# A change to a kernel

A Trainium2 kernel in raw Bass. Each change is traced through the code before it is run; then its result is given, and at the end why.

## The inputs

From the reference program:

~~~python
D_MODEL = 1024
BATCH = 1
SEQ = 256
DEPTH = 1
FOURIER_GROUPS = 4
FOURIER_GROUP_DIM = 128
D_FOURIER = FOURIER_GROUPS * FOURIER_GROUP_DIM
D_CONV = D_MODEL
CONV_WIDTH = 3
N_BRANCHES = 2
D_IN_PROJ = D_FOURIER + 3 * D_CONV + N_BRANCHES * D_MODEL
N_EXPERTS = 16
EC_CAPACITY = 2
D_EXPERT = 2048
N_MOD = 6
RMS_EPS = 1e-6
PLE_DIM = 256
HEAD_DIM = 64
DIFF_HEADS = 4
DIFF_QK = 2 * HEAD_DIM
DIFF_V = 2 * HEAD_DIM
DIFF_WIDTH = DIFF_HEADS * DIFF_V
DIL_HEADS = 8
DIL_WIDTH = DIL_HEADS * HEAD_DIM
DIL_PATTERNS = ((128, 1), (512, 4), (2048, 16))
MIX_WIDTH = DIFF_WIDTH + DIL_WIDTH
Q_BLOCK = 128
NORM_EPS = 1e-6
MASK_VALUE = -1e30
IN_SPLIT_SIZES = (
    DIFF_HEADS * DIFF_QK,
    DIFF_HEADS * DIFF_QK,
    DIFF_WIDTH,
    DIL_WIDTH,
    DIL_WIDTH,
    DIL_WIDTH,
    MIX_WIDTH,
)
IN_WIDTH = sum(IN_SPLIT_SIZES)
IN_SPLIT_IDX = tuple(int(v) for v in np.cumsum(IN_SPLIT_SIZES)[:-1])
_drawn_inputs = setup_inputs
def setup_inputs(seed=0):
    out = dict(first_inputs(seed))
    for name, value in second_inputs(seed + 1).items():
        if name != "x":
            out[name + "_2"] = value
    return out
def setup_inputs(seed=0):
    import zlib
    import numpy as np
    out = dict(_drawn_inputs(seed))
    spreads = {}
    factors = {'b_ada': 2.724,
     'g_norm_mix': 6.513,
     'b_gate': 8.0,
     'g_norm_moe': 8.0,
     'b_router': 8.0,
     'g_final': 2.761,
     'mix_norm_g_2': 4.783,
     'diff_q_norm_g_2': 8.0,
     'diff_k_norm_g_2': 8.0,
     'lambda_q1_2': 4.313,
     'lambda_k1_2': 3.138,
     'lambda_k2_2': 2.794,
     'diff_sub_norm_g_2': 8.0,
     'dil_q_norm_g_2': 8.0,
     'dil_k_norm_g_2': 8.0,
     'ple_norm_g_2': 8.0}
    for name, (base, spread) in spreads.items():
        noise = np.random.default_rng([zlib.crc32(name.encode()), seed]).standard_normal(out[name].shape)
        drawn = base * np.exp(spread * noise) if base else spread * noise
        out[name] = __import__('jax').numpy.asarray(drawn.astype(out[name].dtype))
    for name, factor in factors.items():
        out[name] = (out[name] * factor).astype(out[name].dtype)
    return out
~~~

## The kernel

This version passes the check below. Parts that the changes do not touch are left out, as marked.

~~~python
from contextlib import ExitStack
import numpy as np
import concourse.bass as bass
from concourse import mybir
F32 = mybir.dt.float32
F32R = mybir.dt.float32r
ALU = mybir.AluOpType
ACT = mybir.ActivationFunctionType
AX = mybir.AxisListType
P = 128
SEQ, D = 256, 1024
TT = SEQ // P
KD = D // P
BANK = 512
DF = 512
FG = DF // P
NE, CAP, DE = 16, 32, 2048
SLOT = 2048
RING = 16
# ... lines 20 to 25 left out
HEAD_SLOTS = ADA0 + WIN + ADA1 + ADA2 + WF + WCO + WO
EXPERT_SLOTS = 24
HEAD_PARTS, HEAD_RING = 4, RING - 4
# ... lines 29 to 34 left out
def shape_constants():
# ... lines 36 to 41 left out
    slots = np.broadcast_to(np.arange(CAP) + 1, (P, CAP))
    small = np.concatenate([np.eye(P), slots], 1)
# ... lines 44 to 51 left out
    return {n: np.ascontiguousarray(v, dtype=np.float32) for n, v in
            dict(dft_seq=dft_seq, dft_group=dft_group, small=small, bias=bias).items()}
HEAD_UNITS = [("fourier_in", 2), ("v0", 2), ("seq01", 0), ("c0", 2), ("seq23", 0), ("v1", 2),
              ("group", 0), ("b0", 2), ("c1", 2), ("b1", 2), ("ga0", 2), ("ga1", 2), ("ya0", 1), ("ya1", 1),
              ("gb0", 2), ("gb1", 2), ("yb0", 2), ("yb1", 2)]
MIX_UNIT = len(HEAD_UNITS)
TAIL_UNITS = [("q_diff", 2), ("k_diff", 2), ("q_dil", 2), ("turn_k_diff", 0), ("turn_q_diff", 0), ("scale_row", 0), ("k_dil", 2),
              ("v_diff", 2), ("v_dil", 2), ("turn_w0", 0), ("turn_k_dil", 0), ("turn_q_dil", 0), ("turn_w1", 0), ("pv_diff", 0),
              ("z0", 2), ("turn_e0a", 0), ("turn_e0b", 0), ("pv_dil0", 0), ("z1", 2), ("turn_e1a", 0), ("turn_e1b", 0),
# ... lines 61 to 69 stand in the diff
WO_COLUMNS = (0, 2, 1, 3)
MIX_BANK = ((0, 2), (1, 3), (4, 5), (6, 7))
TURN_BANK = ((0, 0), (1, 1), (2, 2), (3, 0))
X_MIXED = 2 * WO
def build(nc, t, out):
    ctx = ExitStack()
    with ctx:
        def sem(name):
            return ctx.enter_context(nc.semaphore(name))
        BASE = 16512
        ring = nc.alloc_sbuf_tensor_at("ring", [P, RING, SLOT], F32, offset=BASE)
        ring_r = [nc.alloc_sbuf_tensor_at(f"ring_r{p}", [P, SLOT], F32R, offset=BASE + p * SLOT * 4) for p in range(RING)]
        psum = ctx.enter_context(nc.psum_tensor("psum", [P, 8, BANK], F32))
# ... lines 83 to 89 left out
        def shaped(ap, **dims):
            names = list(dims)
# ... lines 92 to 101 left out
        ones = own(P)
# ... lines 103 to 107 left out
        c_act = own(KD)
# ... lines 109 to 132 left out
        ht_hi, ht_lo = parts("ht_hi", ht_at, KD), parts("ht_lo", stage + 7688, KD)
# ... lines 134 to 138 left out
        st_hi, st_lo = parts("st_hi", stage + 3592, KD), parts("st_lo", xr_at, KD)
# ... lines 140 to 194 left out
        def bank(b, **dims):
            return shaped(psum[:, b, :], **dims) if dims else psum[:, b, :]
# ... lines 197 to 203 left out
        slot_used = sem("slot_used")
        memset_done = sem("memset_done")
        hi_ready, lo_ready = sem("hi_ready"), sem("lo_ready")
        out_half, gate_half = sem("out_first_half"), sem("gate_first_half")
        vec_turned, vec_ready = sem("vec_turned"), sem("vec_ready")
# ... lines 209 to 214 stand in the diff
        fm_hi_ready, st_hi_ready, st_ready, z_hi_ready, z_ready = (sem(n) for n in ("fm_hi_ready", "st_hi_ready", "st_ready", "z_hi_ready", "z_ready"))
        x_ready, zero_ready = sem("x_ready"), sem("zero_ready")
        shift_ready, base_done, base_ready = sem("shift_ready"), sem("base_done"), sem("base_ready")
        mix_done, x_turned, xt_act, xt_dve = (sem(n) for n in ("mix_done", "x_turned", "xt_act", "xt_dve"))
        slot_ready, taken = sem("slot_ready"), sem("taken")
        first_ready, second_ready = sem("first_ready"), sem("second_ready")
# ... lines 221 to 245 left out
        ada = [[rows_of(w_ada, (b * SLOT, (b + 1) * SLOT), k, 1) for k in range(KD)] for b in range(3)]
        head_stream = list(ada[0])
        first_slot = {f"ada0_{k}": k for k in range(KD)}
        for u, (name, _) in enumerate(HEAD_UNITS):
# ... lines 250 to 264 left out
        for name, _ in TAIL_UNITS:
# ... lines 266 to 285 left out
        def place(s):
            if s < HEAD_SLOTS:
                return head_position(s)
            if s < FIRST_TAIL:
                return expert_place(s - HEAD_SLOTS)
            return TAIL_START + (s - FIRST_TAIL) % TAIL_RING
# ... lines 292 to 297 left out
        def slot_in(s, **dims):
            return shaped(ring[:, place(s), :], **dims)
        def released(e):
            return max(b for b in range(0, e, 2) if expert_place(b) == expert_place(e)) + 2
        def arrived(eng, s):
            p, n = landing[s]
            eng.wait_ge(loaded[p], 16 * n)
# ... lines 305 to 322 left out
        def plan(units, tag):
            for u, (name, slots) in enumerate(units):
                if slots == 2 and name not in ROWS_UNITS:
                    ready_at[tag, u, 0] = (slot_used, first_slot[name] + 1)
# ... lines 327 to 329 left out
                if slots:
                    ready_at[tag, u, 1] = (slot_used, first_slot[name] + slots)
# ... lines 332 to 334 left out
        plan(HEAD_UNITS, "head")
        plan(TAIL_UNITS, "tail")
        def await_bank(eng, tag, u, j):
            s, n = ready_at[tag, u, j]
            eng.wait_ge(s, n)
        def reads_before(sems, u):
            return u // 2 + (1 if sems is free else 0)
        def await_read(eng, sems, u):
            for j in range(2):
                eng.wait_ge(sems[2 * (u % 2) + j], reads_before(sems, u) + 1)
# ... lines 345 to 350 stand in the diff
        def room(i, n=1):
            assert tail_room[i + n - 1] == tail_room[i] + n - 1
            return ring[:, tail_room[i]:tail_room[i] + n, :].rearrange("p a b -> p (a b)")
        bias = shaped(room(0, 3), t=TT, h=12, s=SEQ)
# ... lines 355 to 359 left out
        def _(sp):
            for s, src in enumerate(head_stream):
                if s == X_AFTER:
                    sp.dma_start(x, t["x"][0].rearrange("(t p) d -> p t d", p=P)).then_inc(x_loaded, 16)
                if s == first_slot["v0"]:
                    sp.dma_start(dfts, t["dft_seq"].rearrange("(t p) n -> p t n", p=P)).then_inc(dft_loaded, 16)
# ... lines 366 to 371 stand in the diff
                w = t[("w_gate_e", "w_up_e", "w_down_e")[j // 8]][0]
                w = w[bass.ds(2 * i + h, 1)]
                rows, k = (2 * P, 2) if j < 16 else (4 * P, 4)
                first = (j % 8) // 2 * rows
                src = w[:, first:first + rows, :].rearrange("e (p k) n -> p (e k) n", k=k)
                at = expert_place(e)
                to = extra[:, at - RING:at - RING + 2, :] if at >= RING else ring[:, at:at + 2, :]
                sp.dma_start(shaped(to.rearrange("p a b -> p (a b)"), k=k, n=src.shape[2]), src).then_inc(loaded[at], 16)
            def load_alone(i, e):
                h, j = divmod(e % (2 * EXPERT_SLOTS), EXPERT_SLOTS)
                at = expert_place(e)
                src = t["w_down_e"][0][bass.ds(2 * i + h, 1)][:, (j - 16) // 2 * 4 * P:((j - 16) // 2 + 1) * 4 * P, :]
                src = src.rearrange("e (p j k) n -> j p (e k) n", j=2, k=2)[e % 2]
                sp.dma_start(shaped(ring[:, at, :], k=2, n=D), src).then_inc(loaded[at], 16)
            def load_first(d):
# ... lines 387 to 392 stand in the diff
            for d in range(PAIRS, PAIRS + EXTRA):
                load_first(d)
            for used, d in ((2, 4), (2, 6), (4, 5), (4, 7)):
                sp.wait_ge(slot_used, HEAD_SLOTS - WO + used)
                load_first(d)
            for e in range(EXPERT_SLOTS - 4, EXPERT_SLOTS):
                sp.wait_ge(slot_used, HEAD_SLOTS + released(e - e % 2) + e % 2 - 1)
                load_alone(0, e)
            for e in range(EXPERT_SLOTS, 2 * EXPERT_SLOTS, 2):
                sp.wait_ge(slot_used, HEAD_SLOTS + released(e))
                load_pair(0, e)
            with sp.Fori(1, NE // 2 - 1) as i:
                for e in range(2 * EXPERT_SLOTS, 4 * EXPERT_SLOTS, 2):
                    sp.wait_ge(slot_used, 2 * EXPERT_SLOTS * i + (HEAD_SLOTS - 2 * EXPERT_SLOTS + released(e)))
                    load_pair(i, e)
            for e in range((NE - 2) * EXPERT_SLOTS, NE * EXPERT_SLOTS - 4, 2):
                sp.wait_ge(slot_used, HEAD_SLOTS + released(e))
                load_pair(NE // 2 - 1, e)
            for e in range(NE * EXPERT_SLOTS - 4, NE * EXPERT_SLOTS):
                sp.wait_ge(slot_used, HEAD_SLOTS + released(e - e % 2) + e % 2 - 1)
                load_alone(NE // 2 - 1, e)
            for n, src in enumerate(tail_stream):
                s = FIRST_TAIL + n
                sp.wait_ge(slot_used, FIRST_TAIL - TAIL_RING + n + 1 if n < TAIL_RING else s - TAIL_RING + 1)
                sp.dma_start(slot_in(s, k=src.shape[1], n=src.shape[2]), src).then_inc(loaded[place(s)], 16)
            for c in range(3):
                sp.wait_ge(out_ready, TT * (c + 1))
                cols = slice(c * HALF, (c + 1) * HALF)
                sp.dma_start(out[0, :, cols].rearrange("(t p) d -> p t d", p=P), x[:, :, cols]).then_inc(stored, 16)
            for tt in range(TT):
                sp.wait_ge(out_ready, TT * 3 + tt + 1)
                sp.dma_start(out[0, tt * P:(tt + 1) * P, 3 * HALF:], x[:, tt, 3 * HALF:]).then_inc(stored, 16)
            sp.wait_ge(stored, 16 * 5)
        @block.gpsimd
        def _(pool):
            nc.gpsimd.memset(ones, 1.0).then_inc(memset_done, 1)
# ... lines 429 to 458 left out
            pool.wait_ge(slot_used, HEAD_SLOTS + RING + 2 * EXTRA)
# ... lines 460 to 469 left out
            pool.wait_ge(slot_used, first_slot["q_diff"] + 1)
            pool.dma_start(bias, t["bias"].rearrange("(t p) h s -> p t h s", p=P)).then_inc(bias_loaded, 16)
        @block.tensor
        def _(pe):
            mm = nc.tensor.matmul
            def end_first(ins):
                ins.then_inc(first_ready, 1)
            def end_second(ins, slots):
                if slots:
                    ins.then_inc(slot_used, slots)
                else:
                    ins.then_inc(second_ready, 1)
            def split_product(to, left, right, start, stop):
                mm(to, left[0], right[0], start=start, stop=False)
                mm(to, left[0], right[1], start=False, stop=False)
                return mm(to, left[1], right[0], start=False, stop=stop)
            def split_slot(s, **dims):
                if s == first_slot["fourier_in"]:
                    pe.wait_ge(first_lo, 1)
# ... lines 489 to 502 stand in the diff
                    for k in range(KD):
                        if await_k and tt == 0:
                            await_k(k)
                        last = split_product(to(tt), [a[:, k, tt * P:(tt + 1) * P] for a in act_parts], [h[:, k, :] for h in w],
# ... lines 507 to 509 left out
                last.then_inc(slot_used, 1)
            def rows_product(s, u, await_k=None):
                for i in range(2):
                    columns_rows(s + i, lambda tt: bank(2 * (u % 2) + tt)[:, i * HALF:(i + 1) * HALF], (ht_hi, ht_lo),
                                 await_k if i == 0 else None, end_first if i else None)
# ... lines 515 to 518 left out
            def turn_norm(n, banks):
                if n == 0:
                    pe.wait_ge(xr_ready, 2)
                for q in range(4):
                    if n >= 3 and q % 2 == 0:
                        pe.wait_ge(x_ready, X_MIXED + (2 if n == 3 else 8) + q)
                    for c in range(2):
                        for tt in range(TT):
                            to = bank(banks[q], c=2, t=TT, m=P)[:, c, tt, :]
# ... lines 528 to 535 stand in the diff
                              start=(k == 0), stop=(k == KD - 1), tile_position=(0, 32 * g))
                last.then_inc(slot_used, 1)
            def turn_modulation(b, to):
                pe.wait_ge(mod_rows_ready, b + 1)
                for c in range(4):
                    rows = pairwise(mod_rows[b], c) if b else mod_rows[b][:, c * P:(c + 1) * P]
                    last = nc.tensor.transpose(bank(to, c=4, m=P)[:, c, :], rows, ident)
# ... lines 543 to 545 left out
            nc.tensor.transpose(psum[:, 7, 0:KD], vec1[C_C:C_C + KD, :], ident[0:KD, 0:KD]).then_inc(c_turned, 1)
            pe.wait_ge(c_ready, 1)
            for k in range(KD):
                if k == 3:
                    pe.wait_ge(vec_loaded, 16 * VEC_DMAS)
                    nc.tensor.transpose(psum[:, 7, P:2 * P], vec1, ident)
                    for j in range(2):
                        last = nc.tensor.transpose(psum[:, 7, 2 * P + 16 * j:2 * P + 16 * j + 12], pairwise(vec3[0:12, :], j), ident[0:12, 0:12])
                    last.then_inc(vec_turned, 1)
                if k == 6:
# ... lines 556 to 568 stand in the diff
                            pe.wait_ge(lo_ready, 1)
                        pe.wait_ge(free[k // 2], 1)
                    rows_product(first_slot[name], u, norm_part)
# ... lines 572 to 578 stand in the diff
                        await_read(pe, free, head_u["fourier_in"])
                    for j in range(2):
                        g = 2 * (name == "seq23") + j
                        for tt in range(TT):
                            last = mm(bank(2 * (u % 2) + j), u_rows[:, tt, g * P:(g + 1) * P], dfts[:, tt, :], start=(tt == 0), stop=(tt == 1))
                        end_first(last) if j == 0 else end_second(last, 0)
                elif name == "group":
                    await_read(pe, free, head_u["seq23"])
                    for j in range(2):
                        for c in range(2):
                            for part in range(2):
                                last = mm(bank(2 * (u % 2) + j, c=2, s=SEQ)[:, c, :], dftg[:, part * P:(part + 1) * P],
                                          ab[:, 2 * j + c, part * SEQ:(part + 1) * SEQ], start=(part == 0), stop=(part == 1))
                        end_first(last) if j == 0 else end_second(last, 0)
                elif name in ("ya0", "ya1"):
                    await_read(pe, free, head_u["group"])
                    w = split_slot(first_slot[name], k=FG, n=BANK)
                    for j in range(2):
                        for c in range(2):
                            at = slice((2 * j + c) * P, (2 * j + c + 1) * P)
# ... lines 599 to 608 stand in the diff
                        turn_modulation(2, 7)
            pe.wait_ge(mod_ready, 2)
            for g, b, first in ((0, 1, 0), (1, 2, 2)):
                for n in range(2):
                    r = 32 * (first + n)
                    mm(bank(4 + 2 * g + n), ones[r:r + 1, :], mod_rows[b][r:r + 1, :], start=True, stop=True,
                       tile_position=(r, 0)).then_inc(gate_row_done, 1)
            w_o = {}
            def mix_product(i, tt, ks):
                if i not in w_o:
                    w_o[i] = split_slot(first_slot["w_o"] + i, k=KD, n=HALF)
                for k in ks:
                    last = split_product(bank(MIX_BANK[i][tt])[:, 0:HALF], [a[:, k, tt * P:(tt + 1) * P] for a in (ht_hi, ht_lo)],
                                         [h[:, k, :] for h in w_o[i]], k == 0, k == KD - 1)
                if ks[-1] == KD - 1:
                    last.then_inc(slot_used if tt else mix_done, 1)
# ... lines 625 to 652 left out
            mm(psum[:, 7, 0:NE], ones, shift_sum, start=True, stop=True).then_inc(base_done, 1)
# ... lines 654 to 720 left out
            def expert(i, h, looped=False, side=False):
# ... lines 722 to 728 left out
                def hidden_product(b):
                    for k in range(KD):
# ... lines 731 to 736 left out
                        last.then_inc(slot_used, 1)
# ... lines 738 to 752 left out
                for j in range(8):
# ... lines 754 to 760 left out
                    last.then_inc(slot_used, 1)
# ... lines 762 to 792 left out
            def out_product(i):
# ... lines 794 to 803 left out
                last.then_inc(slot_used, 1)
            for u, (name, slots) in enumerate(TAIL_UNITS):
# ... lines 806 to 813 left out
                elif name in IN2_CHUNK:
                    rows_product(first_slot[name], u, (lambda k: pe.wait_ge(norm_lo, k // 2 + 1)) if u == 0 else None)
# ... lines 816 to 833 left out
                elif name.startswith("turn_e"):
                    a, part = int(name[6]), "ab".index(name[7])
# ... lines 836 to 888 left out
        def _(act):
# ... lines 890 to 907 left out
            def load_root():
                f(spare_root, ones[:, 0:1], ACT.Sqrt)
            def load_exp():
                f(spare_root, ones[:, 0:1], ACT.Exp)
# ... lines 912 to 917 left out
            def split_ahead(slots):
                for s in slots:
                    arrived(act, s)
                    if s in part_before:
                        act.wait_ge(slot_used, part_before[s] + 1)
                    f(ring_r[part_place[s]][:], ring[:, place(s), :], ACT.Copy).then_inc(hi_ready, 1)
            def split_norm(n, banks, scale):
                for q in range(4):
                    act.wait_ge(norm_turned, 4 * n + q + 1)
                    for c in range(2):
                        k = 2 * q + c
                        ins = f(ht_hi[:, k, :], bank(banks[q], c=2, s=SEQ)[:, c, :], ACT.Copy, scale=scale[:, k:k + 1])
                    ins.then_inc(norm_hi, 1)
            act.wait_ge(c_turned, 1)
# ... lines 932 to 939 stand in the diff
            first, half = ring[:, place(s), :], SLOT // 2
            arrived(act, s)
            f(ring_r[part_place[s]][:, 0:half], first[:, 0:half], ACT.Copy).then_inc(first_hi, 1)
            act.wait_ge(mod_ready, 1)
            for q in range(4):
                act.wait_ge(norm_spread, q + 1)
                f(ht_hi[:, 2 * q:2 * q + 2, :], norm_tmp[:, 2 * q:2 * q + 2, :], ACT.Copy).then_inc(norm_hi, 1)
                if q == 0:
                    f(ring_r[part_place[s]][:, half:], first[:, half:], ACT.Copy).then_inc(hi_ready, 1)
            split_ahead([first_slot["fourier_in"] + 1])
# ... lines 950 to 955 stand in the diff
                if name == "fourier_in":
                    await_bank(act, "head", u, 0)
                    f(u_rows[:, 0, :], bank(b), ACT.Copy).then_inc(free[b], 1)
                elif name in ("v0", "v1"):
                    await_bank(act, "head", u, 0)
                    f(vt[:, 0:2, :], bank(b, c=2, s=SEQ), ACT.Copy).then_inc(free[b], 1)
                elif name in ("seq01", "seq23"):
                    await_bank(act, "head", u, 0)
                    f(ab[:, 2 * (name == "seq23"), :], bank(b), ACT.Copy).then_inc(free[b], 1)
                elif name == "group":
                    for j in range(2):
                        await_bank(act, "head", u, j)
                        f(fm_hi[:, 2 * j:2 * j + 2, :], bank(b + j, c=2, s=SEQ), ACT.Copy).then_inc(fm_hi_ready, 1)
                elif name in ("b0", "b1"):
                    for j in range(2):
                        k = 4 * int(name[1]) + 2 * j
                        act.wait_ge(free[b + j], u // 2 + 2)
                        f(st_hi[:, k:k + 2, :], conv[:, 2 * j:2 * j + 2, :], ACT.Copy).then_inc(st_hi_ready, 1)
                elif name in ("yb0", "yb1"):
                    for j in range(2):
                        k = 4 * int(name[2]) + 2 * j
                        act.wait_ge(free[b + j], u // 2 + 2)
                        f(ht_hi[:, k:k + 2, :], ga[:, k:k + 2, :], ACT.Copy).then_inc(z_hi_ready, 1)
# ... lines 979 to 1000 left out
            def keep_turned(i):
                c = WO_COLUMNS[i]
                act.wait_ge(x_turned, i + 1)
                f(xt[:, 2 * c:2 * c + 2, :], bank(TURN_BANK[i][0], c=2, s=SEQ), ACT.Copy).then_inc(xt_act, 1)
# ... lines 1005 to 1017 left out
            def expert(i, h):
                act.wait_ge(slot_used, 2 * EXPERT_SLOTS * i + (HEAD_SLOTS + h * EXPERT_SLOTS + 8))
                f(sig_a, bank(0), ACT.Sigmoid).then_inc(sig_ready, 1)
                act.wait_ge(gw_turned, 2 * i + (h + 1))
                f(gwt, bank(3, t=4, m=P)[:, 0:TT, :], ACT.Copy).then_inc(gwt_ready, 1)
                act.wait_ge(act_turned, 2 * i + (h + 1))
                f(act_t, bank(0, c=4, m=P), ACT.Copy).then_inc(act_t_ready, 1)
# ... lines 1025 to 1030 left out
            for n in range(2):
                for tt in range(TT):
                    act.wait_ge(pp_done, 2 * n + tt + 1)
                    f(pp[:, tt, n * BANK:(n + 1) * BANK], bank(tt), ACT.Copy).then_inc(pp_kept, 1)
# ... lines 1035 to 1048 left out
            def unit(name):
                u = tail_u[name]
                b = 2 * (u % 2)
                if name in ("q_diff", "k_diff", "q_dil", "k_dil"):
                    i = ("q_diff", "k_diff", "q_dil", "k_dil").index(name)
                    act.wait_ge(row_scale_ready, 1)
                    for tt in range(TT):
# ... lines 1056 to 1059 left out
                        f(sqt[:, tt, :], bank(b + tt), ACT.Square, scale=r).then_inc(qk_squared, 1)
                        f(qn[i][:, tt, :], bank(b + tt), ACT.Copy, scale=r).then_inc(tfree[b + tt], 1)
                elif name.startswith("turn_q"):
                    i = int(name == "turn_q_dil")
                    await_bank(act, "tail", u, 0)
                    f(qt[i][:, 0:2, :], bank(b, c=2, s=SEQ), ACT.Copy, scale=gain[:, 2 * i:2 * i + 1]).then_inc(tfree[b], 1)
                elif name.startswith("turn_k"):
                    i = int(name == "turn_k_dil")
                    await_bank(act, "tail", u, 0)
                    f(kt[i][:, 0:2, :], bank(b, c=2, s=SEQ), ACT.Copy, scale=gain[:, 2 * i + 1:2 * i + 2]).then_inc(tfree[b], 1)
                elif name in ("v_diff", "v_dil"):
                    at = 512 * (name == "v_dil")
                    await_bank(act, "tail", u, 0)
                    f(v[:, 0, at:at + 512], bank(b), ACT.Copy, scale=stat[:, 3, 3, 0:1]).then_inc(tfree[b], 1)
                elif name == "scale_row":
                    await_bank(act, "tail", u, 0)
                    f(scale_row[:, 0:P], bank(b)[:, 0:P], ACT.Copy).then_inc(tfree[b], 1)
# ... lines 1077 to 1084 left out
                elif name.startswith(("turn_w", "turn_e")):
                    i = {"turn_w0": 0, "turn_w1": 8, "turn_e0a": 0, "turn_e0b": 8, "turn_e1a": 0, "turn_e1b": 8}[name]
                    await_bank(act, "tail", u, 0)
                    f(wt[:, i:i + 4, :], bank(b, i=4, m=P), ACT.Copy).then_inc(tfree[b], 1)
                elif name == "pv_diff":
                    act.wait_ge(qk_mean, 4)
                    for tt in range(TT):
                        await_bank(act, "tail", u, tt)
                        f(sqt[:, tt, :], bank(b + tt), ACT.Square).then_inc(qk_squared, 1)
                        f(cat[:, tt, 0:512], bank(b + tt), ACT.Copy).then_inc(tfree[b + tt], 1)
                elif name.startswith("turn_cat"):
                    act.wait_ge(slot_used, first_slot["z1"] + 2)
                    for j in range(2):
                        k = 4 * int(name[-1]) + 2 * j
                        act.wait_ge(tfree[b + j], reads_before(tfree, u) + 1)
                        f(ht_hi[:, k:k + 2, :], szt[:, k:k + 2, :], ACT.Copy).then_inc(yt_hi_ready, 1)
# ... lines 1101 to 1168 left out
            for c in range(4):
                for tt in range(TT):
                    if tt:
                        act.wait_ge(slot_used, first_slot["w_gate"] + c + 1)
                    else:
                        act.wait_ge(gate_half, c + 1)
                    f(gt[:, tt, c * HALF:(c + 1) * HALF], bank(gate_bank(c, tt))[:, 0:HALF], ACT.Sigmoid,
                      scale=stat[:, 4, 3, tt:tt + 1]).then_inc(gate_sig, 1)
        @block.vector
        def _(dve):
# ... lines 1179 to 1185 left out
            def mean_rows(n, halves=False, quarters=False):
# ... lines 1187 to 1191 left out
                V.tensor_scalar(stat[:, n, 1, :], stat[:, n, 0, :], 1.0 / D, EPS, ALU.mult, ALU.add).then_inc(mean_ready, 1)
# ... lines 1193 to 1207 left out
            def rest(to, whole, hi, ready):
                V.tensor_tensor(to, whole, hi.bitcast(F32), ALU.subtract).then_inc(ready, 1)
            def split_norm(banks, scale, at):
                for q in range(4):
                    dve.wait_ge(norm_hi, at + q + 1)
                    for c in range(2):
                        k = 2 * q + c
                        ins = V.scalar_tensor_tensor(ht_lo[:, k, :], bank(banks[q], c=2, s=SEQ)[:, c, :], scale[:, k:k + 1],
# ... lines 1216 to 1224 left out
            V.tensor_copy(c_rep, c_act.unsqueeze(2).broadcast_to([P, KD, 32])).then_inc(c_ready, 1)
            dve.wait_ge(vec_turned, 1)
            V.tensor_copy(col, psum[:, 7, P:2 * P]).then_inc(vec_ready, 1)
            dve.wait_ge(vec_ready, 1)
            for n, at in enumerate((C_GMOE, C_BADA + Q_SHIFT_F, C_BADA + Q_SCALE_F)):
                src = psum[:, 7, 2 * P:2 * P + 32].rearrange("p (j r) -> p r j", j=2)[:, 4 * n:4 * n + 4, :]
# ... lines 1231 to 1238 left out
            V.tensor_copy(gain[:, 0:5 + KD], psum[:, 6, 0:5 + KD]).then_inc(gain_ready, 1)
# ... lines 1240 to 1243 left out
            V.scalar_tensor_tensor(mod_a[:, 0:KD], mod_t[:, Q_SCALE_M:Q_SCALE_M + KD], 1.0, col[:, C_GMIX:C_GMIX + KD],
                                   ALU.add, ALU.mult).then_inc(mod_ready, 1)
            dve.wait_ge(mod_ready, 1)
            def spread(q):
                dve.wait_ge(norm_turned, q + 1)
                for k in (2 * q, 2 * q + 1):
                    ins = V.tensor_scalar(norm_tmp[:, k, :], bank(k // 2, c=2, s=SEQ)[:, k % 2, :], mod_a[:, k:k + 1],
                                          mod_t[:, Q_SHIFT_M + k:Q_SHIFT_M + k + 1], ALU.mult, ALU.add)
                ins.then_inc(norm_spread, 1)
# ... lines 1253 to 1258 stand in the diff
            dve.wait_ge(first_hi, 1)
            V.tensor_tensor(ring_r[place(s)][:, 0:half], first[:, 0:half], first_r[:, 0:half].bitcast(F32), ALU.subtract).then_inc(first_lo, 1)
            spread_rest(0)
# ... lines 1262 to 1264 left out
            V.tensor_tensor(ring_r[place(s)][:, half:], first[:, half:], first_r[:, half:].bitcast(F32), ALU.subtract).then_inc(lo_ready, 1)
            spread_rest(1)
            spread(3)
            spread_rest(2)
            spread_rest(3)
            split_ahead([first_slot["fourier_in"] + 1])
# ... lines 1271 to 1276 stand in the diff
                elif name in ("v0", "v1"):
                    await_bank(dve, "head", u, 1)
                    V.tensor_copy(vt[:, 2:4, :], bank(b + 1, c=2, s=SEQ)).then_inc(free[b + 1], 1)
# ... lines 1280 to 1286 left out
                elif name in ("c0", "c1"):
# ... lines 1288 to 1294 left out
                    for tap in range(3):
                        for c in range(4):
# ... lines 1297 to 1300 left out
                            else:
                                ins = V.scalar_tensor_tensor(conv[:, c, :], src, col[:, w:w + 1], conv[:, c, :], ALU.mult, ALU.add)
# ... lines 1303 to 1318 left out
                elif name in ("yb0", "yb1"):
                    await_read(dve, free, head_u["gb" + name[2]])
                    await_read(dve, free, head_u["ya" + name[2]])
                    for j in range(2):
# ... lines 1323 to 1326 left out
                        V.tensor_tensor(ga[:, k:k + 2, :], ga[:, k:k + 2, :], gate, ALU.add).then_inc(free[b + j], 1)
# ... lines 1328 to 1331 left out
                    if name == "yb0":
                        modulation_columns(1, 6)
                        modulation_columns(2, 7)
                        V.scalar_tensor_tensor(mod_a[:, KD:2 * KD], mod_t[:, Q_SCALE_F:Q_SCALE_F + KD], 1.0, col[:, C_GMOE:C_GMOE + KD],
                                               ALU.add, ALU.mult).then_inc(mod_ready, 1)
            split_ahead([first_slot["w_o"] + 2, first_slot["w_o"] + 3])
            dve.wait_ge(lam_loaded, 64)
            for n in range(2):
                link(V.tensor_tensor(lam_in[:, 2 * n, :], lam_in[:, 2 * n, :], lam_in[:, 2 * n + 1, :], ALU.mult))
                V.tensor_reduce(lam_s[:, n:n + 1], lam_in[:, 2 * n, :], AX.X, ALU.add).then_inc(lam_sums, 1)
            dve.wait_ge(gate_bias_loaded, 32)
            for g, row in ((0, gm_row), (1, gf_row)):
                for n in range(2):
                    dve.wait_ge(gate_row_done, 2 * g + n + 1)
                    cols = slice(n * BANK, (n + 1) * BANK)
                    V.tensor_tensor(row[:, cols], bank(4 + 2 * g + n), row[:, cols], ALU.add).then_inc(gate_row_ready, 1)
            dve.wait_ge(gate_row_ready, 2)
            dve.wait_ge(router_loaded, 32)
            dve.wait_ge(mod_ready, 2)
# ... lines 1351 to 1355 left out
            V.tensor_reduce(shift_sum, wr_shift.rearrange("p k e -> p e k"), AX.X, ALU.add).then_inc(shift_ready, 1)
            def mix_quarter(i, tt):
                c = WO_COLUMNS[i]
                cols = slice(c * HALF, (c + 1) * HALF)
                if tt:
                    dve.wait_ge(slot_used, first_slot["w_o"] + i + 1)
# ... lines 1362 to 1367 left out
                V.tensor_tensor(x[:, tt, cols], x[:, tt, cols], tmp, ALU.add).then_inc(x_ready, 1)
# ... lines 1369 to 1375 left out
            V.tensor_tensor(base, psum[:, 7, 0:NE], br, ALU.add).then_inc(base_ready, 1)
# ... lines 1377 to 1388 left out
            for tt in range(TT):
                ins = V.scalar_tensor_tensor(logit[:, tt, :], psum[:, 5, tt * NE:(tt + 1) * NE], stat[:, 1, 3, tt:tt + 1], base, ALU.mult, ALU.add)
# ... lines 1391 to 1410 left out
            def gathered_rows(h, n):
# ... lines 1412 to 1419 left out
                V.tensor_tensor(cur[h], cur[h], spread(mod_t[:, Q_SHIFT_F:Q_SHIFT_F + KD]), ALU.add).then_inc(cur_ready, 1)
# ... lines 1421 to 1432 left out
            with dve.Fori(0, NE // 2) as i:
                for h in range(2):
# ... lines 1435 to 1438 left out
                    dve.wait_ge(slot_used, 2 * EXPERT_SLOTS * i + (HEAD_SLOTS + h * EXPERT_SLOTS + 16))
                    V.tensor_tensor(act_h, bank(1), sig_a, ALU.mult).then_inc(act_ready, 1)
                    dve.wait_ge(slot_used, 2 * EXPERT_SLOTS * i + (HEAD_SLOTS + (h + 1) * EXPERT_SLOTS))
# ... lines 1442 to 1445 left out
            def head_sums(n, width, heads):
# ... lines 1447 to 1451 left out
                V.tensor_scalar(head_stat[:, 1, 0:nh], head_stat[:, 0, 0:nh], 1.0 / width, EPS, ALU.mult, ALU.add).then_inc(qk_mean, 1)
# ... lines 1453 to 1465 left out
            def score_rows(a):
                dve.wait_ge(bias_loaded, 16)
                s = scores[a % 2].rearrange("p (m j c) s -> p m j c s", j=2, c=2)
                for m in range(2):
                    dve.wait_ge(scores_done, 2 * a + m + 1)
                    for c in range(2):
# ... lines 1472 to 1475 left out
                        V.scalar_tensor_tensor(s[:, m, :, c, :], bank(4 + 2 * m + c, j=2, s=SEQ), SCALE, pos, ALU.mult, ALU.add).then_inc(scores_read, 1)
# ... lines 1477 to 1479 left out
            def diff_weights(a):
# ... lines 1481 to 1487 left out
                for hh in range(4):
                    ins = V.scalar_tensor_tensor(s[:, 2 * hh, :], s[:, 2 * hh + 1, :], soft[:, a, 3, 2 * hh + 1:2 * hh + 2], s[:, 2 * hh, :],
# ... lines 1490 to 1502 left out
            def cat_gate(i):
                u = tail_u[f"turn_cat{i}"]
                dve.wait_ge(z_gated, 2 * i + 2)
                for j in range(2):
                    await_bank(dve, "tail", u, j)
                    b, k = 2 * (u % 2) + j, 4 * i + 2 * j
                    if i == 0:
                        ins = V.scalar_tensor_tensor(szt[:, k:k + 2, :], bank(b, c=2, s=SEQ), sub_gain, szt[:, k:k + 2, :], ALU.mult, ALU.mult)
                    else:
                        ins = V.tensor_tensor(szt[:, k:k + 2, :], bank(b, c=2, s=SEQ), szt[:, k:k + 2, :], ALU.mult)
# ... lines 1513 to 1554 left out
            def add_half(n):
                cols = slice(n * BANK, (n + 1) * BANK)
                for tt in range(TT):
                    V.tensor_tensor(x[:, tt, cols], x[:, tt, cols], bank(4 + 2 * tt + n), ALU.add).then_inc(x_ready, 1)
# ... lines 1559 to 1648 left out
            dve.wait_ge(slot_used, first_slot["w_out"] + 4)
# ... lines 1650 to 1655 left out
            for c in range(4):
                cols = slice(c * HALF, (c + 1) * HALF)
                for tt in range(TT):
                    dve.wait_ge(gate_sig, 2 * c + tt + 1)
                    link(V.tensor_tensor(gt[:, tt, cols], gt[:, tt, cols], pp[:, tt, cols], ALU.mult))
                    V.tensor_tensor(x[:, tt, cols], x[:, tt, cols], gt[:, tt, cols], ALU.add).then_inc(out_ready, 1)
# ... lines 1662 to 1686 left out
~~~

## The check

Each version is built for the chip and then run in the instruction-level simulator with its race detector on. The run must end, and the outputs must be finite and agree with the reference within bounds. A version can fail by a data race, a semaphore race, a deadlock, NaN or inf, wrong values, a read of memory that it has not written, or a refusal by the build. The simulator fills memory that was never written with NaN and refuses most reads of bytes that still belong to an earlier tile.

## Change 1, to the kernel above

~~~diff
--- before.py
+++ after.py
@@ -61,9 +61,9 @@
               ("turn_cat0", 0), ("pv_dil1", 0), ("turn_cat1", 0)]
 SCORES_AFTER = {"scale_row": 0, "k_dil": 1, "turn_w1": 2, "turn_e0b": 3}
 ROWS_UNITS = ("fourier_in", "q_diff", "k_diff", "v_diff", "q_dil", "k_dil", "v_dil")
-ADA_BEFORE = {u: [divmod(n, KD)] for n, u in enumerate(list(range(1, 13)))}
-ADA_BEFORE |= {14: [divmod(12, KD), divmod(13, KD)], 15: [divmod(14, KD)], 16: [divmod(15, KD)]}
-ADA_BEFORE = {u: [(1 + b, k) for b, k in steps] for u, steps in ADA_BEFORE.items()}
+ADA_PER_UNIT = {1: 1, 2: 1, 6: 1, 7: 1, 8: 1, 10: 1, 11: 2, 12: 2, 13: 1, 14: 1, 15: 2, 16: 2}
+ADA_ORDER = iter([(b, k) for b in (1, 2) for k in range(KD)])
+ADA_BEFORE = {u: [next(ADA_ORDER) for _ in range(n)] for u, n in ADA_PER_UNIT.items()}
 X_AFTER = 3
 IN_CHUNK = {"fourier_in": 0, "v0": 1, "v1": 2, "b0": 3, "b1": 4, "c0": 5, "c1": 6, "ga0": 7, "ga1": 8, "gb0": 9, "gb1": 10}
 IN2_CHUNK = {"q_diff": 0, "k_diff": 1, "v_diff": 2, "q_dil": 3, "k_dil": 4, "v_dil": 5, "z0": 6, "z1": 7}
@@ -209,6 +209,7 @@
         sig_c_ready, c_ready = sem("sig_c_ready"), sem("c_ready")
         mod_rows_ready, mod_turned, mod_ready = sem("mod_rows_ready"), sem("mod_turned"), sem("mod_ready")
         gate_row_done, gate_row_ready = sem("gate_row_done"), sem("gate_row_ready")
+        ada_weighted, ada_added, ada_summed = sem("ada_slots_weighted"), sem("ada_slots_added"), sem("ada_partitions_summed")
         squared, mean_ready, root_ready, scale_ready, xr_ready = (sem(n) for n in ("squared", "mean_ready", "root_ready", "scale_ready", "xr_ready"))
         norm_turned = sem("norm_turned")
         norm_spread, norm_hi, norm_lo = sem("norm_spread"), sem("norm_hi"), sem("norm_lo")
@@ -345,6 +346,19 @@
         SCATTER_BANKS = [4 + 2 * tt + n for n in range(2) for tt in range(TT)]
         def gate_bank(c, tt):
             return (4 + c if c < 2 else c - 2) + 2 * tt
+        ada_steps = [bk for u in sorted(ADA_BEFORE) for bk in ADA_BEFORE[u]]
+        ada_adds_before = {(b, k): (KD - 1) * (b - 1) + k for b, k in ada_steps}
+        ada_slot = {first_slot[f"ada{b}_{k}"]: (b, k) for b, k in ada_steps}
+        def ada_before(u):
+            since = max((v for v in range(u) if HEAD_UNITS[v][1]), default=-1)
+            return sum(len(ADA_BEFORE.get(v, ())) for v in range(since + 1, u + 1))
+        def sum_moved_on(eng, s):
+            if s in ada_slot:
+                b, k = ada_slot[s]
+                if k == KD - 1:
+                    eng.wait_ge(ada_summed, b)
+                else:
+                    eng.wait_ge(ada_added, ada_adds_before[b, k + 1])
         head_u = {name: u for u, (name, _) in enumerate(HEAD_UNITS)}
         tail_u = {name: u for u, (name, _) in enumerate(TAIL_UNITS)}
         head_ahead = split_slots(HEAD_UNITS, [first_slot["w_o"], first_slot["w_o"] + 1])
@@ -366,6 +380,7 @@
                     sp.dma_start(dftg, t["dft_group"]).then_inc(dft_loaded, 16)
                 if s >= HEAD_RING:
                     sp.wait_ge(slot_used, s - HEAD_RING + 1)
+                    sum_moved_on(sp, s - HEAD_RING)
                 sp.dma_start(slot_in(s, k=src.shape[1], n=src.shape[2]), src).then_inc(loaded[place(s)], 16)
             def load_pair(i, e):
                 h, j = divmod(e % (2 * EXPERT_SLOTS), EXPERT_SLOTS)
@@ -387,6 +402,8 @@
                 load_pair(0, 2 * d)
             for d in range(4):
                 sp.wait_ge(slot_used, HEAD_SLOTS - HEAD_RING + 2 * d + 2)
+                for s in range(HEAD_SLOTS - HEAD_RING + 2 * d, HEAD_SLOTS - HEAD_RING + 2 * d + 2):
+                    sum_moved_on(sp, s)
                 load_first(d)
             sp.wait_ge(z_ready, 4)
             sp.wait_ge(gate_row_done, 4)
@@ -489,14 +506,14 @@
                 else:
                     pe.wait_ge(lo_ready, len([n for n in split_no if n <= s]))
                 return [shaped(ring_r[p][:], **dims) for p in (part_place[s], place(s))]
-            def transposed_product(s, u, act_parts):
+            def transposed_product(s, u, act_parts, others=0):
                 for j in range(2):
                     w = split_slot(s + j, k=KD, n=HALF)
                     for c in range(2):
                         for k in range(KD):
                             last = split_product(bank(2 * (u % 2) + j, c=2, s=SEQ)[:, c, :], [h[:, k, c * P:(c + 1) * P] for h in w],
                                                  [a[:, k, :] for a in act_parts], k == 0, k == KD - 1)
-                    last.then_inc(slot_used, 1)
+                    last.then_inc(slot_used, 1 if j else 1 + others)
             def columns_rows(s, to, act_parts, await_k=None, before_last=None):
                 w = split_slot(s, k=KD, n=HALF)
                 for tt in range(TT):
@@ -528,8 +545,14 @@
                             cols = slice((2 * q + c) * P, (2 * q + c + 1) * P)
                             last = nc.tensor.transpose(to, (x if n else xr)[:, tt, cols], ident)
                     last.then_inc(norm_turned, 1)
-            def modulation(b, k, to):
-                s = first_slot[f"ada{b}_{k}"]
+            def sum_partitions(b, to):
+                pe.wait_ge(ada_added, ada_adds_before[b, KD - 1])
+                for g in range(4):
+                    last = mm(psum[32 * g:32 * g + 32, to, :], ones[:, 0:32], slot_in(first_slot[f"ada{b}_{KD - 1}"], g=4, n=512)[:, g, :],
+                              start=True, stop=True, tile_position=(0, 32 * g))
+                last.then_inc(ada_summed, 1)
+            def modulation(k, to):
+                s = first_slot[f"ada0_{k}"]
                 arrived(pe, s)
                 for g in range(4):
                     last = mm(psum[32 * g:32 * g + 32, to, :], c_rep[:, k, :], slot_in(s, g=4, n=512)[:, g, :],
@@ -556,13 +579,14 @@
                     turn_norm(0, range(4))
                     pe.wait_ge(gain_loaded, 160)
                     nc.tensor.transpose(psum[:, 6, 0:5 + KD], vec2[0:5 + KD, :], ident[0:5 + KD, 0:5 + KD]).then_inc(gain_turned, 1)
-                modulation(0, k, 4)
+                modulation(k, 4)
             turn_modulation(0, 5)
             for u, (name, slots) in enumerate(HEAD_UNITS):
-                for bk in ADA_BEFORE.get(u, ()):
-                    if bk == (1, 0):
-                        pe.wait_ge(mod_ready, 1)
-                    modulation(*bk, 3 + bk[0])
+                for b, k in ADA_BEFORE.get(u, ()):
+                    if k == KD - 1:
+                        if b == 1:
+                            pe.wait_ge(mod_ready, 1)
+                        sum_partitions(b, 3 + b)
                 if name == "fourier_in":
                     def norm_part(k):
                         if k == KD // 2:
@@ -572,7 +596,7 @@
                     continue
                 begin(free, u)
                 if name in IN_CHUNK:
-                    transposed_product(first_slot[name], u, (ht_hi, ht_lo))
+                    transposed_product(first_slot[name], u, (ht_hi, ht_lo), ada_before(u))
                 elif name in ("seq01", "seq23"):
                     if name == "seq01":
                         pe.wait_ge(dft_loaded, 32)
@@ -599,10 +623,10 @@
                             for k in range(FG):
                                 last = split_product(bank(2 * (u % 2) + j, c=2, s=SEQ)[:, c, :], [h[:, k, at] for h in w],
                                                      (fm_hi[:, k, :], fm_lo[:, k, :]), k == 0, k == FG - 1)
-                        end_first(last) if j == 0 else end_second(last, slots)
+                        end_first(last) if j == 0 else end_second(last, slots + ada_before(u))
                 else:
                     pe.wait_ge(st_ready, 4)
-                    transposed_product(first_slot[name], u, (st_hi, st_lo))
+                    transposed_product(first_slot[name], u, (st_hi, st_lo), ada_before(u))
                     if name == "yb0":
                         pe.wait_ge(gain_ready, 1)
                         turn_modulation(1, 6)
@@ -932,8 +956,16 @@
             f(sig_c, psum[:, 7, 0:KD], ACT.Sigmoid).then_inc(sig_c_ready, 1)
             squares(0, lambda tt: act.wait_ge(x_loaded, 16))
             roots(0)
+            def weigh_ada(b, k):
+                s = first_slot[f"ada{b}_{k}"]
+                arrived(act, s)
+                w = ring[:, place(s), :]
+                f(w, w, ACT.Copy, scale=c_act[:, k:k + 1]).then_inc(ada_weighted, 1)
             def modulation_rows(b, from_bank):
-                act.wait_ge(slot_used, first_slot[f"ada{b}_{KD - 1}"] + 1)
+                if b:
+                    act.wait_ge(ada_summed, b)
+                else:
+                    act.wait_ge(slot_used, first_slot[f"ada0_{KD - 1}"] + 1)
                 f(mod_rows[b], bank(from_bank), ACT.Copy).then_inc(mod_rows_ready, 1)
             modulation_rows(0, 4)
             s = first_slot["fourier_in"]
@@ -950,6 +982,9 @@
             for u, (name, _) in enumerate(HEAD_UNITS):
                 b = 2 * (u % 2)
                 split_ahead(head_ahead[u])
+                for b, k in ADA_BEFORE.get(u + 1, ()):
+                    if k == 0:
+                        weigh_ada(b, k)
                 if name == "yb0":
                     modulation_rows(1, 4)
                     modulation_rows(2, 5)
@@ -1253,6 +1288,15 @@
             def spread_rest(q):
                 dve.wait_ge(norm_hi, q + 1)
                 rest(ht_lo[:, 2 * q:2 * q + 2, :], norm_tmp[:, 2 * q:2 * q + 2, :], ht_hi[:, 2 * q:2 * q + 2, :], free[q])
+            def add_ada(b, k):
+                s = first_slot[f"ada{b}_{k}"]
+                arrived(dve, s)
+                w, before = (ring[:, place(first_slot[f"ada{b}_{n}"]), :] for n in (k, k - 1))
+                if k == 1:
+                    dve.wait_ge(ada_weighted, b)
+                else:
+                    dve.wait_ge(ada_added, ada_adds_before[b, k - 1])
+                V.scalar_tensor_tensor(w, w, c_act[:, k:k + 1], before, ALU.mult, ALU.add).then_inc(ada_added, 1)
             s = first_slot["fourier_in"]
             first, first_r, half = ring[:, place(s), :], ring_r[part_place[s]], SLOT // 2
             spread(0)
@@ -1271,6 +1315,9 @@
             for u, (name, _) in enumerate(HEAD_UNITS):
                 b = 2 * (u % 2)
                 split_ahead(head_ahead[u])
+                for b, k in ADA_BEFORE.get(u + 1, ()):
+                    if k:
+                        add_ada(b, k)
                 if name == "fourier_in":
                     await_bank(dve, "head", u, 1)
                     V.tensor_copy(u_rows[:, 1, :], bank(b + 1)).then_inc(free[b + 1], 1)
~~~

### Trace

1. The hunks in order.
- `ADA_PER_UNIT`/`ADA_BEFORE`: a new spread of the 16 slots of ada1 and ada2 over the head units, so every `first_slot` from 10 up can move.
- Three new semaphores: `ada_weighted`, `ada_added`, `ada_summed`.
- Helpers `ada_adds_before`, `ada_slot`, `ada_before`, `sum_moved_on`.
- SP: extra waits in the head stream and before four `load_first` calls.
- PE: `transposed_product` takes `others`; `modulation` serves block 0 only; `sum_partitions` is new on banks 4 and 5; `ya` counts extra slots.
- ACT: `weigh_ada` scales a ring slot in place; `modulation_rows` waits on `ada_summed` for b > 0.
- DVE: `add_ada` accumulates from one ring slot into the next.

2. Layout. The counts 1+1+1+1+1+1+2+2+1+1+2+2 give 16, so `next(ADA_ORDER)` never runs dry; the insertion order of the dict is the unit order. The tuples (b, k) keep the old form. With each unit's ada slots ahead of it: ada0 0-7; fourier_in 8,9; ada1_0 10, v0 11,12; ada1_1 13, c0 14,15; v1 16,17; ada1_2 18, ada1_3 19, b0 20,21; ada1_4 22, c1 23,24; b1 25,26; ada1_5 27, ga0 28,29; ada1_6, ada1_7 30,31, ga1 32,33; ada2_0, ada2_1 34,35, ya0 36; ada2_2 37, ya1 38; ada2_3 39, gb0 40,41; ada2_4, ada2_5 42,43, gb1 44,45; ada2_6, ada2_7 46,47, yb0 48,49; yb1 50,51; w_o 52-55. The stream-building lines are left out; this order follows from the name and the passing form.

3. Does `slot_used` still equal s+1 after slot s of a weight unit? v0: `ada_before(1)` has since=0 and counts 1, so j=0 adds 2: 10 to 12, and 11+1 is 12. c0 (u=3): since=1, units 2 and 3 hold 1, so 13 goes to 15 = 14+1. b0 (u=7): since=5, units 6 and 7 hold 2, so 18 goes to 21 = 20+1. ya0: `end_second(last, slots + ada_before(u))` adds 3, 34 to 37 = 36+1. yb0: 46 plus 3 is 49 = 48+1. Every `ready_at` and `part_before` count is still met by the same matmul. PE alone increments `slot_used`, so no other increment can meet these waits.

4. Now an ada slot can be counted used before DVE has read it. Does SP overwrite it early? `sum_moved_on(sp, s - HEAD_RING)` follows the `slot_used` wait. Slot 22 replaces slot 10 (ada1_0): it waits `ada_added` >= `ada_adds_before[1, 1]` = 1, the add that reads slot 10. Slot 34 replaces 22 (ada1_4): waits 5, the add of k=5, its reader. Slot 43 replaces 31 (ada1_7): waits `ada_summed` >= 1, PE's read. Slot 55 replaces 43 (ada2_5): 7+6 = 13, correct. Slots 44-51 are handed on by the four `load_first` trips; 46 waits 14, 47 waits `ada_summed` 2. All sixteen are covered by a completion increment on the reader.

5. The arithmetic of the chain. ACT writes `w*c_act[:,0]` into ada_b_0. DVE's k=1: `arrived` for its own slot, `ada_weighted` >= b, then w*c + before. For (2,2) it waits `ada_adds_before[2, 1]` = 8, the completed add of (2,1). The explicit wait matters because the Trainium skill says the DVE drain does not make a same-engine read after write safe. At k=7 the slot holds the sum over k per partition. PE multiplies by `ones[:, 0:32]`, giving on 32 partitions of each group g the sum over p and k of c·w. The old product with `c_rep` gave that same replicated row.

6. Operands. `ring` is F32, as is the old matmul's moving operand; `ones` is an `own(P)` tile used later by PE in the same way. `scalar_tensor_tensor` takes two SBUF inputs and a [P,1] scalar, all starting at partition 0, output equal to in0 elementwise. `ACT.Copy` with a [P,1] scale stands already in `split_norm`. These are legal.

7. Who has written `c_act` and `ones` before the new reads? `c_act` precedes `c_rep` and `c_ready`; ACT has waited `mod_ready` >= 1, which DVE raises after `c_ready`. DVE's own write of `c_act` and the wait before `c_rep` lie in left-out lines, but the passing `c_rep` copy reads it long before `add_ada`. `ones` comes from Pool's memset; ACT reads `ones[:,0:1]` in `load_root`, and PE's sum follows `ada_added`, which follows `ada_weighted` on ACT. The exact `memset_done` wait is left out, so the chain alone does not show this order.

8. PSUM banks. Bank 4 was read by `modulation_rows(0, 4)` and bank 5 written by `turn_modulation(0, 5)`. Before sum b=1 PE waits `mod_ready` >= 1, which stands behind both reads. Head units use 2*(u%2)+j, that is banks 0-3. Four column groups each use `start=True` in their own quadrant; the skill's rule that `first_mm` clears bits per bank and quadrant leaves the others intact. ACT reads 4 and 5 only after `ada_summed`, attached to the last matmul, and matmuls complete in order.

9. Can the waits form a cycle? DVE handles the adds of unit u+1 in trip u. Trip 1 needs slot 13, free after slot 1. Trip 5: slot 18 needs `slot_used` 7. Trip 7: slot 22 needs 11, met by v0's j=0, plus one add from trip 1. Trip 10: slots 30,31 need 19 and 20, met by b0's j=0 (21), PE unit 7. Trip 13: slot 39 needs 28 (ga0, unit 10) and 6 adds, done in trip 10. Trip 14: slots 42,43 need 32 (ga1, unit 11), 7 adds and `ada_summed` 1, raised by PE before unit 11 from trip 10's adds. Trip 15: 46,47 need 36 (ya0, unit 12) and adds 8, 9 from trips 11, 12. Each trip needs PE units at least two back.

10. Could a split of a later slot in an earlier trip stall behind such an add? Slot 25 waits for trip 5, slot 34 for trip 9, slot 39 for trip 10, slot 49 for trip 13 (ada2_3), slot 51 and 54 for trip 14, 55 for trip 15. `head_ahead` is left out; with four part places it cannot run more than about two units ahead, so trip 9 asks at most for 32,33 and trip 13 at most for 44,45. ACT's weigh in trip 11 needs slot 34, freed by trip 9's add. PE at unit 16 waits 14 adds from trip 15, and ACT's `modulation_rows(2, 5)` stands in trip 16 after them.

11. The `loaded` waits: a place's next DMA starts only after the add or sum that follows the `arrived` wait, so each count is met by one landing.

12. Weighing: nothing printed fails. The riskiest new access is the in-place accumulation in ring slots that `slot_used` already counts as free; `eng.wait_ge(ada_added, ada_adds_before[b, k + 1])` with its `ada_summed` twin closes it. What remains is doubt about left-out lines, chiefly the splitting lookahead and a reuse of `c_act`. The forecast is a pass.

Verdict before the run: it passes the check (chance of passing: 84 in 100).

### Result

The version failed with a data race.

~~~text
PsumBankConflict: PSUM bank conflict (core 0): Activation READ(psum) and the earlier PE WRITE(psum) both use PSUM bank 1, partitions 0-31, and nothing orders them: the earlier instruction is PE instruction #134 and engine Activation is only synchronized with PE instructions through #129.
Prior Instruction I-769 :  PE Matmult out=[dt.float32@psum_set+768:[[4096, 128], [1, 256]]] in=[dt.float32r@ring_r1_51_set+256:[[2048, 128], [1, 256]], dt.float32r@ht_hi_67_set+384:[[2048, 128], [1, 128]]] start_tensor_calc=False stop_tensor_calc=False tile_size=(128, 128) tile_position=(0, 0) 
Current Instruction I-4760 : ACT Activation wait:S[first_ready]>=1 out=[dt.float32@arena_66_set+7176:[[20400, 128], [1, 512]]] in=[dt.float32@psum_set+512:[[4096, 128], [1, 512]], 0, 1, 0] func=ActivationFunctionType.Copy  update:S[head_bank1_read]++1
~~~

## Trying a fix

Activation's Copy waits `first_ready` >= 1 and reads bank 1 (psum offset 512), bumping `head_bank1_read`; the earlier PE Matmult writes offset 768, bank 1's second half. That is the `fourier_in` copy in trip 0, which should read bank 0: `b = 2 * (u % 2)` gives 0. The added `for b, k in ADA_BEFORE.get(u + 1, ())` then unpacks (1, 0) into the same `b`, so `bank(b)` and `free[b]` name bank 1, whose second-half product `first_ready` does not cover. The same header on Vector makes its trip 0 read `bank(b + 1)` as bank 2, and later trips inherit 1 or 2 likewise. A repair must keep the bank number across both loops. Renaming the step does that; PE's similar loop is harmless in its printed branches, which recompute `2 * (u % 2)`.

~~~diff
--- before.py
+++ after.py
@@ -983,7 +983,7 @@
                 b = 2 * (u % 2)
                 split_ahead(head_ahead[u])
-                for b, k in ADA_BEFORE.get(u + 1, ()):
-                    if k == 0:
-                        weigh_ada(b, k)
+                for step in ADA_BEFORE.get(u + 1, ()):
+                    if step[1] == 0:
+                        weigh_ada(*step)
                 if name == "yb0":
                     modulation_rows(1, 4)
@@ -1316,7 +1316,7 @@
                 b = 2 * (u % 2)
                 split_ahead(head_ahead[u])
-                for b, k in ADA_BEFORE.get(u + 1, ()):
-                    if k:
-                        add_ada(b, k)
+                for step in ADA_BEFORE.get(u + 1, ()):
+                    if step[1]:
+                        add_ada(*step)
                 if name == "fourier_in":
                     await_bank(dve, "head", u, 1)
~~~

With `step` as loop variable, `b` stays 0 or 2 in every trip on both engines, so each copy reads the bank its wait covers and raises the right `free` count. The same slots are weighed and added in the same order, so no count or space changes. The risk is a second fault hidden behind this early stop: a wait cycle through the left-out `head_ahead`, or an unordered access to a ring slot. The printed counts hold, so a pass is likely. Chance of passing: 85 in 100.

The patched version passed the check.

The pass confirms that `step` cures the fault: both engines keep their bank number, and the weighing, adds and waits of the change stay whole. It adds no ordering and gives up nothing. The two renames ran together, so neither is proven alone, and the patched version was not run on a chip. One sentence above is too wide: `b` is reset at the head of each trip, so only trips whose next unit has an entry in `ADA_BEFORE` rebind it, and trips 2, 3, 4, 8, 16 and 17 keep their own value. The tensor engine's loop still binds `b` and `k`, harmlessly in its printed branches.

## Why change 1 failed

The Trainium skill's page on PSUM decides the case: two engines may not use one bank and quadrant at once. Before the change, `b` kept the value of `2 * (u % 2)`, so each copy read the bank that its wait covered.

A chip would be harmed. The skill says that such an overlap raises `PSUM_COLLISION` and the read mostly gets wrong data. Apart from that, `u_rows[:, 0, :]` would come from the wrong bank (not run).

The trace in hindsight. Step 8 left the gap. It states "Head units use 2*(u%2)+j, that is banks 0-3" and lets that stand for the evacuating engines, without checking that `b` still holds the unit's first bank when it is used. Step 9 followed the slots and waits of the new loops but not the names they bind. Step 12's "nothing printed fails" is false, since the assignment, the loop header and the later uses of `b` are all printed.

Step 9's freedom from deadlock is also doubtful for the failing version. Before `seq01` PE waits for `reads_before(free, 0) + 1` = 2 on `free[0]`. `spread_rest(0)` gives 1, and the ACT copies of trips 0 and 1 both raise `free[1]`, so a hang there is likely (not run). In the patched version trip 0 raises `free[0]` again. The recounted slot numbers and add counts of steps 2 to 4 hold.

To carry over. When a change puts a Python loop inside a body, check whether the loop's target names rebind a name that the body reads later, such as a bank or semaphore index. If they do, carry the rebound value into every later use, here `bank(...)` and `free[...]`, in each trip in which the inner loop runs at least once.
